# A change to a kernel

A Trainium2 kernel in Tile. Each change is traced through the code before it is run; then its result is given, and at the end why.

## The inputs

From the reference program:

~~~python
D_MODEL = 1024
BATCH = 1
SEQ = 1024
DEPTH = 2
GRID_W = 64
CTX_LEN = 256
HEAD_DIM = 64
MIX_HEADS = D_MODEL // HEAD_DIM
A_Q_HEADS = MIX_HEADS // 2
A_KV_HEADS = A_Q_HEADS // 4
B_Q_HEADS = MIX_HEADS - A_Q_HEADS
B_KV_HEADS = B_Q_HEADS // 4
WINDOW = 128
BLOCK = 128
NA_ROWS = 8
NA_COLS = 16
NA_QCOLS = 16
NA_KCOLS = NA_QCOLS + NA_COLS
C_HEADS = D_MODEL // (2 * HEAD_DIM)
C_V_DIM = 2 * HEAD_DIM
D_FF = 4 * D_MODEL
ROPE_THETA = 10000.0
EPS = 1e-6
A_QW = A_Q_HEADS * HEAD_DIM
A_KVW = A_KV_HEADS * HEAD_DIM
B_QW = B_Q_HEADS * HEAD_DIM
B_KVW = B_KV_HEADS * HEAD_DIM
EVEN_WIDTHS = (A_QW, A_KVW, A_KVW, B_QW, B_KVW, B_KVW)
EVEN_IN = A_QW + 2 * A_KVW + B_QW + 2 * B_KVW
EVEN_OUT = A_QW + B_QW
C_QKW = C_HEADS * 2 * HEAD_DIM
C_VW = C_HEADS * C_V_DIM
ODD_IN = 2 * C_QKW + C_VW
kernel_name = 'hybrid_dit_window_natten_diffattn'
_drawn_inputs = setup_inputs
def setup_inputs(seed: int = 0) -> dict:
    key = jax.random.key(seed)
    ks = jax.random.split(key, 22)
    n_even = (DEPTH + 1) // 2
    n_odd = DEPTH // 2
    def nrm(k, shape, s):
        return jax.random.normal(k, shape, jnp.float32) * s
    return {
        'x': nrm(ks[0], (BATCH, SEQ, D_MODEL), 1.0),
        'c': nrm(ks[1], (BATCH, D_MODEL), 1.0),
        'ctx': nrm(ks[2], (BATCH, CTX_LEN, D_MODEL), 1.0),
        'c_ctx': nrm(ks[3], (D_MODEL,), 1.0),
        'ada_w': nrm(ks[4], (DEPTH, D_MODEL, 6 * D_MODEL), 0.5 * D_MODEL ** -0.5),
        'ada_b': nrm(ks[5], (DEPTH, 6 * D_MODEL), 0.01),
        'norm1_g': 1.0 + nrm(ks[6], (DEPTH, D_MODEL), 0.05),
        'norm2_g': 1.0 + nrm(ks[7], (DEPTH, D_MODEL), 0.05),
        'even_w_in': nrm(ks[8], (n_even, D_MODEL, EVEN_IN), D_MODEL ** -0.5),
        'even_w_out': nrm(ks[9], (n_even, EVEN_OUT, D_MODEL), EVEN_OUT ** -0.5),
        'a_sink': nrm(ks[10], (n_even, A_Q_HEADS), 0.5),
        'b_rpb': nrm(ks[11], (n_even, B_Q_HEADS, 2 * NA_ROWS - 1, 2 * NA_COLS - 1), 0.1),
        'odd_w_in': nrm(ks[12], (n_odd, D_MODEL, ODD_IN), D_MODEL ** -0.5),
        'odd_w_out': nrm(ks[13], (n_odd, C_VW, D_MODEL), C_VW ** -0.5),
        'lam_q1': nrm(ks[14], (n_odd, HEAD_DIM), 0.1),
        'lam_k1': nrm(ks[15], (n_odd, HEAD_DIM), 0.1),
        'lam_q2': nrm(ks[16], (n_odd, HEAD_DIM), 0.1),
        'lam_k2': nrm(ks[17], (n_odd, HEAD_DIM), 0.1),
        'subln_g': 1.0 + nrm(ks[18], (n_odd, C_V_DIM), 0.05),
        'mlp_w1': nrm(ks[19], (DEPTH, D_MODEL, D_FF), D_MODEL ** -0.5),
        'mlp_w2': nrm(ks[20], (DEPTH, D_FF, D_MODEL), D_FF ** -0.5),
        'final_g': 1.0 + nrm(ks[21], (D_MODEL,), 0.05),
    }
def setup_inputs(seed=0):
    import zlib
    import numpy as np
    out = dict(_drawn_inputs(seed))
    spreads = {}
    factors = {'norm1_g': 6.887,
     'a_sink': 8.0,
     'b_rpb': 8.0,
     'lam_q1': 64.0,
     'lam_k1': 3.922,
     'lam_q2': 4.345,
     'subln_g': 7.004}
    for name, (base, spread) in spreads.items():
        noise = np.random.default_rng([zlib.crc32(name.encode()), seed]).standard_normal(out[name].shape)
        drawn = base * np.exp(spread * noise) if base else spread * noise
        out[name] = jnp.asarray(drawn.astype(out[name].dtype))
    for name, factor in factors.items():
        out[name] = (out[name] * factor).astype(out[name].dtype)
    return out
~~~

## The kernel

This version passes the check below. Parts that the changes do not touch are left out, as marked.

~~~python
import math
from contextlib import ExitStack
import numpy as np
import concourse.bass as bass
import concourse.tile as tile
from concourse import mybir
from concourse.masks import make_identity
from concourse._compat import with_exitstack
F32 = mybir.dt.float32
F32R = mybir.dt.float32r
AF = mybir.ActivationFunctionType
OP = mybir.AluOpType
AX = mybir.AxisListType
PSUM = bass.MemoryType.PSUM
DRAM = bass.MemoryType.DRAM
P = 128
D = 1024
NX = 1024
NC = 256
NT = NX + NC
KC = D // P
NFF = 32
EPS = 1e-6
BIG = 1e30
TILES = [(0, 512), (512, 512), (1024, 256)]
# ... lines 26 to 32 stand in the diff
SKEW2 = 1
COMB = 0
SHUF = [(i + 16) % 32 for i in range(32)]
def f32(ap):
    return ap.bitcast(F32)
class Pool:
    def __init__(self, tc, name, bufs=1, **kw):
        self.bufs = bufs if isinstance(bufs, dict) else {"": bufs}
        kw.setdefault("reuse_waits", "tile")
        if kw.get("space") == DRAM:
            del kw["reuse_waits"]
        self.cm = tc.tile_pool(name=name, bufs=1, **kw)
    def __enter__(self):
        self.pool = self.cm.__enter__()
        return self
    def __exit__(self, *a):
        return self.cm.__exit__(*a)
    def tile(self, shape, dtype, name, tag=None):
        tag = tag or name
        return self.pool.tile(shape, dtype, name=name, tag=tag, bufs=self.bufs.get(tag, self.bufs.get("", 1)))
@with_exitstack
def body(ctx: ExitStack, tc: tile.TileContext, ap):
    nc = tc.nc
    act, dve, pool, pe, sp = nc.scalar, nc.vector, nc.gpsimd, nc.tensor, nc.sync
    const = ctx.enter_context(Pool(tc, "const", 1))
# ... lines 58 to 67 stand in the diff
    ones = const.tile([P, P], F32, name="ones")
    pool.memset(ones, 1.0)
    mhalf = const.tile([P, 8], F32, name="mhalf")
    pool.memset(mhalf, -0.5)
    zero = const.tile([P, 1], F32, name="zero")
    pool.memset(zero, 0.0)
    def col_const(name, shape):
        t = const.tile(shape, F32, name=name)
        sp.dma_start(t, ap[name])
        return t
    cc = col_const("cc", [P, KC, 2])
    adab = col_const("ada_b", [P, 2, 48])
    n1g = col_const("norm1_g", [P, 2, KC])
    n2g = col_const("norm2_g", [P, 2, KC])
    subg = col_const("subln_g", [P, 1])
    sil = const.tile([P, KC, 32], F32, name="sil")
    pool.memset(sil, 0.0)
    se = small.tile([P, KC, 2], F32, name="se")
    act.activation(se, cc, AF.Exp, scale=-1.0)
    dve.tensor_scalar(se, se, 1.0, None, op0=OP.add)
    dve.reciprocal(se, se)
    dve.tensor_tensor(sil[:, :, 0:2], cc, se, op=OP.mult)
# ... lines 90 to 99 stand in the diff
                    "(k p) n -> p k n", p=P
                ),
            )
            for g in range(4):
                pe.matmul(
                    acc[32 * g : 32 * g + 32, :256],
                    lhsT=sil[:, half * 4 + g, :],
                    rhs=w[:, g, :],
                    start=(half == 0),
                    stop=(half == 1),
                    tile_position=(0, 32 * g),
                )
        sb = small.tile([P, 256], F32, name="adas")
        act.copy(sb, acc[:, :256])
        for b in range(2):
            pe.transpose(acc[:, 256 + b * P : 256 + b * P + P], sb[:, b * P : b * P + P], ident)
        red = small.tile([P, 2, 2], F32, name="adar")
        dve.tensor_reduce(
            red,
            acc[:, 256:512].rearrange("p (b g c) -> p b c g", b=2, g=4)[:, :, 0:2, :],
            axis=AX.X,
            op=OP.add,
        )
        dve.tensor_tensor(
            ada[layer][:, 2 * j : 2 * j + 2, :],
            red,
            adab[:, layer, 2 * j : 2 * j + 2].unsqueeze(2).to_broadcast([P, 2, 2]),
            op=OP.add,
        )
    def ada_gs(layer, gs, g, c0):
        dve.scalar_tensor_tensor(
            gs,
            ada[layer][:, c0 : c0 + KC, :],
            1.0,
            g[:, layer, :].unsqueeze(2).to_broadcast([P, KC, 2]),
            op0=OP.add,
            op1=OP.mult,
        )
    def wload(src, shape):
        st = wp.tile([P, 1024], F32, name="wst", tag="st")
        sp.dma_start(st, src)
        wh = wp.tile([P, 1024], F32R, name="wh", tag="wh")
        wl = wp.tile([P, 1024], F32R, name="wl", tag="wl")
        act.copy(wh, st)
        dve.tensor_tensor(wl, st, f32(wh), op=OP.subtract)
        return [w.rearrange("p (a b) -> p a b", b=shape) for w in (wh, wl)]
    def mm3(out, wh, wl, xh, xl, first, last):
        pe.matmul(out, lhsT=wh, rhs=xh, start=first, stop=False)
        pe.matmul(out, lhsT=wh, rhs=xl, start=False, stop=False)
        pe.matmul(out, lhsT=wl, rhs=xh, start=False, stop=last)
    def rstd_cols(ssq, nb):
        m = small.tile([P, 4], F32, name="ms")
        dve.tensor_scalar(m[:, :nb], ssq, 1.0 / D, EPS, op0=OP.mult, op1=OP.add)
# ... lines 153 to 155 left out
    def bcast(r, nb, psp, tag, sbp):
        dg = sbp.tile([P, 4, P], F32, name="dg", tag="tmp")
        for j in range(nb):
            dve.tensor_scalar(dg[:, j, :], ident, r[:, j : j + 1], None, op0=OP.mult)
        ps = psp.tile([P, 512], F32, name="rbp", tag=tag)
# ... lines 161 to 163 left out
        rb = sbp.tile([P, 512], F32, name="rb", tag="rb")
        act.copy(rb[:, : nb * P], ps[:, : nb * P])
        return rb
    def stats(h, w, psp, tag, sbp):
        nb = w // P
        acc = sbp.tile([P, 512], F32, name="sqa", tag="tmp")
        for k in range(KC):
            dst = acc if k == 0 else sbp.tile([P, 512], F32, name="sq", tag="tmp")
            act.activation(dst[:, :w], h[:, k, :w], AF.Square)
            if k:
                dve.tensor_tensor(acc[:, :w], acc[:, :w], dst[:, :w], op=OP.add)
        ps = psp.tile([P, 512], F32, name="sqt", tag=tag)
# ... lines 176 to 182 left out
    def modulate(t, h, rb, gs, layer, s0, y, sbp):
        w = TILES[t][1]
        c = 1 if t == 2 else 0
        yh, yl = y
        for k in range(KC):
            z = sbp.tile([P, 512], F32, name="z", tag="tmp")
            sh = ada[layer][:, s0 + k, c : c + 1]
            dve.scalar_tensor_tensor(
                z[:, :w], h[:, k, :w], gs[:, k, c : c + 1], rb[:, :w], op0=OP.mult, op1=OP.mult
            )
            act.activation(yh[:, k, :w], z[:, :w], AF.Identity, bias=sh)
            dve.scalar_tensor_tensor(
                yl[:, k, :w], z[:, :w], sh, f32(yh[:, k, :w]), op0=OP.add, op1=OP.subtract
            )
    def split(src, w, sbp):
        hi = sbp.tile([P, 512], F32R, name="hi", tag="tmp")
        lo = sbp.tile([P, 512], F32R, name="lo", tag="tmp")
        act.copy(hi[:, :w], src[:, :w])
        dve.tensor_tensor(lo[:, :w], src[:, :w], f32(hi[:, :w]), op=OP.subtract)
        return hi, lo
    def rope(ps, t, scale, tabs, sbp, grid=False):
        a, w = TILES[t]
        q = sbp.tile([P, 512], F32, name="q", tag="tmp")
# ... lines 206 to 216 left out
        cosT, sinT = tabs
        s = sbp.tile([P, 512], F32, name="s", tag="tmp")
        dve.stream_shuffle(s, q, mask=SHUF)
        pool.tensor_tensor(s, s, sinT[:, a : a + w], op=OP.mult)
        dve.tensor_tensor(q, q, cosT[:, a : a + w], op=OP.mult)
        r = sbp.tile([P, 512], F32, name="r", tag="tmp")
        dve.tensor_tensor(r, q, s, op=OP.add)
        return r
    def new_y(pl, t):
        w = TILES[t][1]
        return (
            pl.tile([P, KC, w], F32R, name=f"yh{t}"),
            pl.tile([P, KC, w], F32R, name=f"yl{t}"),
        )
    def proj(psp, W, y, w):
        ps = psp.tile([P, 512], F32, name="pj", tag="mm")
        for k in range(KC):
            mm3(ps[:, :w], W[0][:, k, :], W[1][:, k, :], y[0][:, k, :w], y[1][:, k, :w], k == 0, k == KC - 1)
        return ps
    def vproj(psp, Ws, y, b):
        ps = psp.tile([P, 512], F32, name="pv", tag="mm")
        sl = slice(b * P, b * P + P)
        for k in range(KC):
            wh, wl = (w[:, k % 4, :] for w in Ws[k // 4])
            yh, yl = y[0][:, k, sl], y[1][:, k, sl]
            pe.matmul(ps[:, :256], lhsT=yh, rhs=wh, start=(k == 0), stop=False)
# ... lines 243 to 251 stand in the diff
            for t in tiles:
                w = TILES[t][1]
                for i in range(GRP):
                    ps = proj(psp, W1[i], y[t], w)
                    r = sbp.tile([P, 512], F32, name="r", tag="tmp")
                    act.activation(r[:, :w], ps[:, :w], AF.Relu)
                    s = sbp.tile([P, 512], F32, name="s", tag="tmp")
                    dve.tensor_tensor(s[:, :w], r[:, :w], r[:, :w], op=OP.mult)
                    ah = sbp.tile([P, 512], F32R, name="ah")
                    al = sbp.tile([P, 512], F32R, name="al")
                    act.copy(ah[:, :w], s[:, :w])
                    dve.tensor_tensor(al[:, :w], s[:, :w], f32(ah[:, :w]), op=OP.subtract)
                    a[t, i] = (ah, al)
            for t in tiles:
                w = TILES[t][1]
                c = 1 if t == 2 else 0
                for blk in range(KC):
                    ps = psp.tile([P, 512], F32, name="m2", tag="mm")
                    for i in range(GRP):
                        ah, al = a[t, i]
                        mm3(
                            ps[:, :w],
                            W2[i][0][:, blk, :],
                            W2[i][1][:, blk, :],
                            ah[:, :w],
                            al[:, :w],
                            i == 0,
                            i == GRP - 1,
                        )
                    dve.scalar_tensor_tensor(
                        h[t][:, blk, :w],
                        ps[:, :w],
                        ada[layer][:, 40 + blk, c : c + 1],
                        h[t][:, blk, :w],
# ... lines 286 to 302 stand in the diff
        rb = bcast(r, w // P, psp, "mm", sbp)
        modulate(t, h, rb, gs, layer, s0, y, sbp)
    kst_pool = Pool(tc, "kst", 1)
# ... lines 306 to 322 stand in the diff
                act.activation(junk, xt, AF.Square, accum_out=ssq[:, j : j + 1])
                for half in range(2):
                    ps = ps0.tile([P, 512], F32, name="xtp", tag="aux")
# ... lines 326 to 373 stand in the diff
    with Pool(tc, "p1", {"": 1, "q": 6, "p": 8, "pT": 3, "bt": 5, "bm": 2, "nmask": 1}) as p1, Pool(tc, "ps1", {"sa": 2, "sc": 2, "pt": 2, "pv": 1, "mx": 1}, space=PSUM) as ps1:
        wmask = p1.tile([P, 384], F32, name="wmask")
        sp.dma_start(wmask, ap["wmask"])
        nsink = p1.tile([P, 8], F32, name="nsink")
        sp.dma_start(nsink, ap["a_sink"][:].unsqueeze(0).to_broadcast([P, 8]))
        dve.tensor_scalar(nsink, nsink, -1.0, None, op0=OP.mult)
        vna = p1.tile([P, 4, 4, P], F32, name="vna")
        for m in range(4):
            for rr in range(4):
                sp.dma_start(
# ... lines 384 to 397 stand in the diff
                out.append(two)
            return out
        def unit(g, q, qsel, band, nband, bias, vband, odst):
# ... lines 401 to 404 left out
            for i, hh in enumerate(HEAD_ORDER):
# ... lines 406 to 409 left out
                if band is not None:
                    S = ps1.tile([P, 512], F32, name="sa")
# ... lines 412 to 416 left out
                S = ps1.tile([P, 512], F32, name="sc")
                pe.matmul(S[:, :256], lhsT=qh, rhs=kst[g][:, NX:NT], start=True, stop=False)
                pe.matmul(S[:, :256], lhsT=ql, rhs=kst[g][:, NX:NT], start=False, stop=True)
# ... lines 420 to 447 left out
            pv = ps1.tile([P, 256], F32, name="pvp", tag="pv")
            vs = vband + [vt[:, 8 + j, g * 64 : g * 64 + 64] for j in range(2)]
            for ci, v in enumerate(vs):
                pt = ps1.tile([P, 512], F32, name="pt", tag="pt")
                for i in range(4):
                    pe.transpose(pt[:, i * P : i * P + P], prob[i][:, ci * P : ci * P + P], ident)
                pT = p1.tile([P, 512], F32, name="pT")
                act.copy(pT, pt)
                for s in range(2):
                    pe.matmul(
                        pv[64 * s : 64 * s + 64, :],
                        lhsT=v,
                        rhs=pT[:, 256 * s : 256 * s + 256],
# ... lines 461 to 464 left out
            for c in range(2):
                oh, ol, shp = odst(c)
                src = shp(pv[:, c * P : c * P + P])
                act.copy(oh, src)
                dve.tensor_tensor(ol, src, f32(oh), op=OP.subtract)
        fill = [(0, j) for j in range(8, 24)] + [(1, j) for j in range(24)]
        def filler():
            if fill:
                i, j = fill.pop(0)
                ada_piece(i, j, ps1, "mx")
# ... lines 475 to 492 stand in the diff
                        ada[0][:, 16 + blk, c : c + 1],
                        hc[:, :w],
# ... lines 495 to 504 stand in the diff
                    g,
                    q,
                    lambda x, j=j: x[:, j * P : j * P + P],
# ... lines 508 to 511 left out
                    lambda c, oh=oh, ol=ol, j=j: (
                        oh[:, c, j * P : j * P + P],
                        ol[:, c, j * P : j * P + P],
# ... lines 515 to 517 left out
                filler()
        out_proj0([2])
        for t in range(2):
# ... lines 521 to 527 stand in the diff
                    n = (b1 - b0) * P
                    qc = nb * P - a
                    oh, ol = oc[t, g]
                    unit(
# ... lines 532 to 537 left out
                        [vt[:, b, g * 64 : g * 64 + 64] for b in range(b0, b1)],
                        lambda c, oh=oh, ol=ol, qc=qc: (oh[:, c, qc : qc + P], ol[:, c, qc : qc + P], lambda x: x),
                    )
                    filler()
            nmask = p1.tile([P, 3, 384], F32, name="nmask")
# ... lines 543 to 549 stand in the diff
                    sp.dma_start(bt, ap["rpb"][4 * (g - 2) + hh, :, 4 - 4 * t : 16 - 4 * t, :])
                    rp.append(bt)
                for m in range(4):
                    k3 = kst[g][:, 0:NX].rearrange("p (r c) -> p r c", c=64)
                    c0 = NA_COL0[m]
                    sft = 16 + c0 - 16 * m
                    def bias(hh, m=m, rp=rp, sft=sft, nmask=nmask):
                        bm = p1.tile([P, 12, 32], F32, name="bm")
                        mm = nmask[:, (0 if m == 0 else 2 if m == 3 else 1), :]
                        pool.tensor_tensor(
                            bm,
                            mm.rearrange("p (r c) -> p r c", c=32),
# ... lines 562 to 565 left out
                    oh, ol = oc[t, g]
                    def odst(c, oh=oh, ol=ol, m=m):
                        v = lambda x: x[:, c, :].rearrange("p (i j) -> p i j", j=64)[:, :, 16 * m : 16 * m + 16]
                        return v(oh), v(ol), lambda x: x.rearrange("p (i j) -> p i j", j=16)
# ... lines 570 to 580 left out
            if t == 1:
                while fill:
                    filler()
# ... lines 584 to 596 stand in the diff
    hp.__enter__()
    yp.__enter__()
    psm = Pool(tc, "psm", 8, space=PSUM)
    psm.__enter__()
    h = {t: load_h(hp, t) for t in (2, 0, 1)}
    y = {t: new_y(yp, t) for t in (0, 2, 1)}
    pm = Pool(tc, "pm", MLP_BUFS)
    pm.__enter__()
    yn = {}
    def norm1(t):
        a, w = TILES[t]
# ... lines 608 to 617 stand in the diff
        sinT = p3.tile([P, NX], F32, name="sinT")
        sp.dma_start(cosT, ap["cosT"])
        sp.dma_start(sinT, ap["sinT"])
        for quart in range(4):
            Ws = [wload(ap["odd_v"][quart, i], 256) for i in range(2)]
            for b in range(10):
                t = 0 if b < 4 else (1 if b < 8 else 2)
# ... lines 625 to 631 stand in the diff
                for t in tiles:
                    a, w = TILES[t]
# ... lines 634 to 649 stand in the diff
        ld = p4.tile([P, 2], F32, name="ld")
        for i in range(2):
            dve.tensor_tensor(lv[:, 2 * i, :], lv[:, 2 * i, :], lv[:, 2 * i + 1, :], op=OP.mult)
            dve.tensor_reduce(ld[:, i : i + 1], lv[:, 2 * i, :], axis=AX.X, op=OP.add)
        act.activation(ld, ld, AF.Exp)
        nlam = p4.tile([P, 1], F32, name="nlam")
        dve.tensor_tensor(nlam, ld[:, 1:2], ld[:, 0:1], op=OP.subtract)
        dve.tensor_scalar(nlam, nlam, -LAM_INIT, None, op0=OP.add)
        gcol = p4.tile([P, 1], F32, name="gcol")
        dve.tensor_scalar(gcol, subg, 1.0 - LAM_INIT, None, op0=OP.mult)
        def out_proj_blk(t, blk):
# ... lines 661 to 673 stand in the diff
            pr = []
            for m in range(2):
                p = p4.tile([P, NT], F32, name="p")
                m3 = small.tile([P, 3], F32, name="m3")
                for ci, (c0, cw) in enumerate(((0, 512), (512, 512), (1024, 256))):
                    S = ps4.tile([P, 512], F32, name="s")
                    for n in range(2):
                        pe.matmul(
                            S[:, :cw],
                            lhsT=q[n][:, m, sl],
                            rhs=kt[:, m, c0 : c0 + cw],
# ... lines 685 to 699 left out
                act.activation(p, p, AF.Exp, bias=nm, scale=-1.0, accum_out=s2[:, m : m + 1])
                pr.append(p)
            return sl, s2, pr
        def stage_b(t, hd, v, sl, s2, pr):
            kap = small.tile([P, 1], F32, name="kap")
            dve.reciprocal(kap, s2[:, 1:2])
            dve.scalar_tensor_tensor(kap, kap, nlam, s2[:, 0:1], op0=OP.mult, op1=OP.mult)
            if COMB == 0:
                dve.scalar_tensor_tensor(pr[0], pr[1], kap, pr[0], op0=OP.mult, op1=OP.add)
            elif COMB == 1:
                act.activation(pr[1], pr[1], AF.Copy, scale=kap)
                pool.tensor_tensor(pr[0], pr[0], pr[1], op=OP.add)
            else:
                dve.tensor_scalar(pr[1], pr[1], kap, None, op0=OP.mult)
                pool.tensor_tensor(pr[0], pr[0], pr[1], op=OP.add)
            pv = ps4.tile([P, P], F32, name="pv", tag="pv")
            for c0, cn in ((0, 4), (4, 4), (8, 2)):
                pt = ps4.tile([P, 512], F32, name="pt", tag="pt")
                for j in range(cn):
                    c = c0 + j
                    pe.transpose(pt[:, j * P : j * P + P], pr[0][:, c * P : c * P + P], ident)
                pT = p4.tile([P, 512], F32, name="pT")
                act.copy(pT[:, : cn * P], pt[:, : cn * P])
                for j in range(cn):
                    c = c0 + j
                    pe.matmul(
                        pv, lhsT=pT[:, j * P : j * P + P], rhs=v[:, c, :], start=(c == 0), stop=(c == 9)
                    )
            return t, hd, sl, s2, pv
        def stage_c(t, hd, sl, s2, pv):
            sq = p4.tile([P, P], F32, name="sq")
            ss = small.tile([P, 1], F32, name="ss")
            act.activation(sq, pv, AF.Square, accum_out=ss)
            e = small.tile([P, 1], F32, name="e")
            dve.tensor_scalar(e, s2[:, 0:1], s2[:, 0:1], EPS, op0=OP.mult, op1=OP.mult)
# ... lines 735 to 737 left out
            o = p4.tile([P, P], F32, name="o")
            dve.tensor_scalar(o, pv, r, None, op0=OP.mult)
            ot = ps4.tile([P, 512], F32, name="ot", tag="pt")
            pe.transpose(ot[:, :P], o, ident)
            oh, ol = oc[t, hd]
            act.activation(oh[:, sl], ot[:, :P], AF.Copy, scale=gcol)
            dve.scalar_tensor_tensor(
                ol[:, sl], ot[:, :P], gcol, f32(oh[:, sl]), op0=OP.mult, op1=OP.subtract
# ... lines 746 to 754 left out
        for t in range(2):
            a = TILES[t][0]
            for hd in range(8):
                oc[t, hd] = tuple(op_.tile([P, 512], F32R, name=n) for n in ("oh", "ol"))
                kt = p4.tile([P, 2, NT], F32R, name="kt")
# ... lines 760 to 775 stand in the diff
                        out_proj_blk(0, hd)
            if t == 1:
                while pending or pend2:
                    push(None)
        for blk in range(KC):
            out_proj_blk(1, blk)
    o_cm.__exit__(None, None, None)
    hp = Pool(tc, "hp1", 1)
    yp = Pool(tc, "yp1", 1)
    psm = Pool(tc, "psm1", 8, space=PSUM)
    pm = Pool(tc, "pm1", MLP_BUFS)
    for x in (hp, yp, psm, pm):
        x.__enter__()
    h = {t: load_h(hp, t) for t in range(2)}
    y = {t: new_y(yp, t) for t in range(2)}
    p6 = Pool(tc, "p6", {"": 2, "fg": 1})
    p6.__enter__()
    fg = p6.tile([P, D], F32, name="fg")
    sp.dma_start(fg, ap["final_g"][:].unsqueeze(0).to_broadcast([P, D]))
    def final(t):
        for j in range(4):
            ss = small.tile([P, 2], F32, name="fss")
            pss = []
            for half in range(2):
                ps = psm.tile([P, 512], F32, name="ft", tag="mm")
                pss.append(ps)
                for k in range(4):
                    pe.transpose(ps[:, k * P : k * P + P], h[t][:, half * 4 + k, j * P : j * P + P], ident)
                sq = p6.tile([P, 512], F32, name="fsq")
                act.activation(sq, ps, AF.Square, accum_out=ss[:, half : half + 1])
            s1 = small.tile([P, 1], F32, name="fs1")
            dve.tensor_tensor(s1, ss[:, 0:1], ss[:, 1:2], op=OP.add)
            r = rstd_cols(s1, 1)
            o = p6.tile([P, D], F32, name="fo")
            for half in range(2):
                sl = slice(half * 512, half * 512 + 512)
# ... lines 812 to 819 stand in the diff
    t = np.arange(NX)
    row = (t // 64).astype(np.float32)
    col = (t % 64).astype(np.float32)
    inv = (np.float32(10000.0) ** (-np.arange(16, dtype=np.float32) / np.float32(16))).astype(np.float32)
# ... lines 824 to 829 left out
    cosT = np.ascontiguousarray(np.tile(cos.T, (2, 1)))
    sinT = np.ascontiguousarray(np.tile((sin * sign).T, (2, 1)))
# ... lines 832 to 835 left out
    for t in range(2):
        for ci, m in enumerate((0, 1, 3)):
# ... lines 838 to 845 left out
    return {"cosT": cosT, "sinT": sinT, "wmask": wmask, "nmask": nmask.reshape(P, 6, 384)}
def _blocks(w):
    k, n = w.shape
# ... lines 849 to 853 left out
def _columns(v, n):
    return np.ascontiguousarray(np.moveaxis(v.reshape(v.shape[:-1] + (n, P)), -1, 0))
def layout(i):
# ... lines 857 to 864 left out
    a = {
        "x": np.ascontiguousarray(np.asarray(i["x"])[0]),
        "ctx": np.ascontiguousarray(np.asarray(i["ctx"])[0]),
        "cc": np.ascontiguousarray(
            np.stack([np.asarray(i["c"])[0], np.asarray(i["c_ctx"])], axis=-1).reshape(KC, P, 2).transpose(1, 0, 2)
# ... lines 870 to 872 left out
        "norm1_g": _columns(np.asarray(i["norm1_g"]), KC),
        "norm2_g": _columns(np.asarray(i["norm2_g"]), KC),
# ... lines 875 to 908 left out
~~~

## The check

Each version is built for the chip and then run in the instruction-level simulator with its race detector on. The run must end, and the outputs must be finite and agree with the reference within bounds. A version can fail by a data race, a semaphore race, a deadlock, NaN or inf, wrong values, a read of memory that it has not written, or a refusal by the build. The simulator fills memory that was never written with NaN and refuses most reads of bytes that still belong to an earlier tile. Tile gives a tile its slot at its first write; tiles of one tag take their slots in the order in which the code first writes them, while other ready work may be reordered; a deadlock over slots is found when the kernel is built.

## Change 1, to the kernel above

~~~diff
--- before.py
+++ after.py
@@ -26,7 +26,7 @@
 LAM_INIT = 0.8 - 0.6 * math.exp(-0.3)
 HEAD_ORDER = (0, 2, 1, 3)
 NA_COL0 = (0, 8, 24, 32)
-XF = 4
+XG = 2
 MLP_BUFS = {"": 1, "tmp": 4, "ah": 6, "al": 6}
 GRP = 2
 SKEW = 1
@@ -58,10 +58,11 @@
     small = ctx.enter_context(Pool(tc, "small", {"": 5, "adas": 2, "adar": 2}))
     wp = ctx.enter_context(Pool(tc, "w", {"st": 3, "wh": 4, "wl": 4}, side="right"))
     dram = ctx.enter_context(Pool(tc, "dram", 1, space=DRAM))
-    hD = dram.tile([P, KC, NT], F32, name="hD")
-    qD = dram.tile([2, D, NT], F32, name="qD")
-    kD = dram.tile([2, D, NT], F32, name="kD")
-    vD = dram.tile([NT, D], F32, name="vD")
+    hD = [dram.tile([P, KC, w], F32, name=f"hD{t}") for t, (_, w) in enumerate(TILES)]
+    qD0 = [[dram.tile([2, 256, w], F32, name=f"qD{t}{g}") for g in range(4)] for t, (_, w) in enumerate(TILES)]
+    qD1 = [[dram.tile([2, P, w], F32, name=f"rD{t}{i}") for i in range(KC)] for t, (_, w) in enumerate(TILES[:2])]
+    kD = [dram.tile([2, P, NT], F32, name=f"kD{i}") for i in range(KC)]
+    vD = [dram.tile([NT, 256], F32, name=f"vD{i}") for i in range(4)]
     nvD = dram.tile([NX, P], F32, name="nvD")
     ident = const.tile([P, P], F32, name="ident")
     make_identity(nc, ident)
@@ -90,10 +91,10 @@
     ada = [const.tile([P, 48, 2], F32, name=f"ada{i}") for i in range(2)]
     gs1 = [const.tile([P, KC, 2], F32, name=f"gs1_{i}") for i in range(2)]
     gs2 = [const.tile([P, KC, 2], F32, name=f"gs2_{i}") for i in range(2)]
-    def ada_piece(layer, j, psp, tag):
+    def ada_piece(layer, j, psp, tag, wsrc=None):
         acc = psp.tile([P, 512], F32, name="acc", tag=tag)
         for half in range(2):
-            w = wp.tile([P, 4, 256], F32, name="adaw", tag="st")
+            w = (wsrc or wp).tile([P, 4, 256], F32, name="adaw", tag="st")
             sp.dma_start(
                 w,
                 ap["ada_w"][layer, half * 512 : half * 512 + 512, j * 256 : j * 256 + 256].rearrange(
@@ -243,9 +244,9 @@
             pe.matmul(ps[:, :256], lhsT=yh, rhs=wl, start=False, stop=False)
             pe.matmul(ps[:, :256], lhsT=yl, rhs=wh, start=False, stop=(k == KC - 1))
         return ps
-    def mlp(layer, fs, tiles, h, y, psp, sbp):
-        for f0 in range(fs[0], fs[1], GRP):
-            grp = range(f0, f0 + GRP)
+    def mlp(layer, g, tiles, h, y, psp, sbp):
+        if True:
+            grp = range(g * GRP, g * GRP + GRP)
             W1 = [wload(ap["mlp_w1"][layer, f], P) for f in grp]
             W2 = [wload(ap["mlp_w2"][layer, f * P : f * P + P, :], P) for f in grp]
             a = {}
@@ -286,17 +287,28 @@
                         op0=OP.mult,
                         op1=OP.add,
                     )
-    def mlp_phase(layer, first, rest, h, y, psp, sbp, after_first):
+    def mlp_phase(layer, first, rest, h, y, psp, sbp, after):
+        ng = NFF // GRP
+        run = lambda g, tiles: mlp(layer, g, tiles, h, y, psp, sbp)
+        norm = lambda t: norm_mod(layer, t, h[t], gs2[layer], 24, y[t], psp, sbp)
         for t in first:
-            norm_mod(layer, t, h[t], gs2[layer], 24, y[t], psp, sbp)
-        mlp(layer, (0, XF), first, h, y, psp, sbp)
+            norm(t)
+        run(0, first)
         for t in rest:
-            norm_mod(layer, t, h[t], gs2[layer], 24, y[t], psp, sbp)
-        mlp(layer, (0, XF), rest, h, y, psp, sbp)
-        mlp(layer, (XF, NFF - XF), list(first) + list(rest), h, y, psp, sbp)
-        mlp(layer, (NFF - XF, NFF), [0], h, y, psp, sbp)
-        after_first()
-        mlp(layer, (NFF - XF, NFF), [t for t in list(first) + list(rest) if t], h, y, psp, sbp)
+            norm(t)
+        for g in range(1, XG):
+            run(g, first)
+        for g in range(XG):
+            run(g, rest)
+        for g in range(XG, ng - XG):
+            run(g, first + rest)
+        order = sorted(first + rest)
+        for i, t in enumerate(order):
+            for g in range(ng - XG, ng):
+                run(g, [t])
+                if i and g == ng - XG:
+                    after(order[i - 1])
+        after(order[-1])
     def norm_mod(layer, t, h, gs, s0, y, psp, sbp):
         w = TILES[t][1]
         r = stats(h, w, psp, "mm", sbp)
@@ -306,17 +318,19 @@
     kst_p = kst_pool.__enter__()
     kst = [kst_p.tile([P, NT], F32R, name=f"kst{g}") for g in range(4)]
     vt = kst_p.tile([P, 10, 256], F32, name="vt")
-    with Pool(tc, "p0", {"": 1, "tmp": 6}) as p0, Pool(tc, "ps0", {"mm": 6, "aux": 2}, space=PSUM) as ps0:
-        cosT = p0.tile([P, NX], F32, name="cosT")
-        sinT = p0.tile([P, NX], F32, name="sinT")
-        y = [new_y(p0, t) for t in range(3)]
-        hs = []
-        for t, (a, w) in enumerate(TILES):
+    with ExitStack() as es:
+        ps0 = es.enter_context(Pool(tc, "ps0", {"mm": 6, "aux": 2}, space=PSUM))
+        p0 = es.enter_context(Pool(tc, "p0", {"": 1, "tmp": 6}))
+        pa = Pool(tc, "pa", {"": 12})
+        pa.__enter__()
+        y = [None] * 3
+        def load_x(t, stp):
+            a, w = TILES[t]
             nb = w // P
             h = p0.tile([P, KC, 512], F32, name="h", tag="h")
             ssq = small.tile([P, 4], F32, name="ssq")
             for j in range(nb):
-                xt = wp.tile([P, 1024], F32, name="xt", tag="st")
+                xt = stp.tile([P, 1024], F32, name="xt", tag="st")
                 src = ap["ctx"][j * P : j * P + P, :] if t == 2 else ap["x"][a + j * P : a + j * P + P, :]
                 sp.dma_start(xt, src)
                 junk = p0.tile([P, 1024], mybir.dt.bfloat16, name="junk")
@@ -326,48 +340,60 @@
                     for k in range(4):
                         kk = half * 4 + k
                         pe.transpose(ps[:, k * P : k * P + P], xt[:, kk * P : kk * P + P], ident)
-                    dve.tensor_copy(
+                    act.copy(
                         h[:, half * 4 : half * 4 + 4, j * P : j * P + P], ps.rearrange("p (k n) -> p k n", k=4)
                     )
-            sp.dma_start(hD[:, :, a : a + w], h[:, :, :w])
+            sp.dma_start(hD[t], h[:, :, :w])
             r = rstd_cols(ssq[:, :nb], nb)
             rb = bcast(r, nb, ps0, "aux", p0)
-            if t == 0:
-                for j in range(8):
-                    ada_piece(0, j, ps0, "mm")
-                ada_gs(0, gs1[0], n1g, 8)
-                sp.dma_start(cosT, ap["cosT"])
-                sp.dma_start(sinT, ap["sinT"])
+            return h, rb
+        h, rb = load_x(0, pa)
+        y[0] = new_y(p0, 0)
+        cosT = p0.tile([P, NX], F32, name="cosT")
+        sinT = p0.tile([P, NX], F32, name="sinT")
+        for j in range(8):
+            ada_piece(0, j, ps0, "mm", pa)
+        ada_gs(0, gs1[0], n1g, 8)
+        Wk = wload(ap["even_qk"][4], P)
+        modulate(0, h, rb, gs1[0], 0, 0, y[0], p0)
+        sp.dma_start(cosT, ap["cosT"])
+        sp.dma_start(sinT, ap["sinT"])
+        pa.__exit__(None, None, None)
+        p0b = es.enter_context(Pool(tc, "p0b", 1))
+        for t in (2, 1):
+            y[t] = new_y(p0b, t)
+        for t in (1, 2):
+            h, rb = load_x(t, wp)
             modulate(t, h, rb, gs1[0], 0, 0, y[t], p0)
         def store_k(g0, hi, lo, a, w):
             for j in range(2):
                 sp.dma_start(f32(kst[g0 + j])[0:64, a : a + w], f32(hi)[64 * j : 64 * j + 64, :w])
                 sp.dma_start(f32(kst[g0 + j])[64:128, a : a + w], f32(lo)[64 * j : 64 * j + 64, :w])
-        def qk_block(blk, is_k, head0, roped):
-            W = wload(ap["even_qk"][blk], P)
-            for t, (a, w) in enumerate(TILES):
+        def qk_block(blk, is_k, head0, roped, tiles, W=None):
+            W = W or wload(ap["even_qk"][blk], P)
+            for t in tiles:
+                a, w = TILES[t]
                 ps = proj(ps0, W, y[t], w)
                 r = rope(ps, t, 1.0 if is_k else -0.125, (cosT, sinT) if roped else None, p0, not (is_k or roped))
                 hi, lo = split(r, w, p0)
                 if is_k:
                     store_k(head0, hi, lo, a, w)
                 else:
-                    sp.dma_start(qD[0, head0 * 64 : head0 * 64 + P, a : a + w], f32(hi)[:, :w])
-                    sp.dma_start(qD[1, head0 * 64 : head0 * 64 + P, a : a + w], f32(lo)[:, :w])
-        if True:
-            qk_block(4, True, 0, True)
-            qk_block(9, True, 2, False)
-            Ws = [wload(ap["even_v"][i], 256) for i in range(2)]
-            for b in range(10):
-                t = 0 if b < 4 else (1 if b < 8 else 2)
-                ps = vproj(ps0, Ws, y[t], b - TILES[t][0] // P)
-                act.copy(vt[:, b, :], ps[:, :256])
-                if b < 8:
-                    sp.dma_start(nvD[b * P : b * P + P, :], vt[:, b, P : 2 * P])
-            for i in range(4):
-                qk_block(i, False, 2 * i, True)
-            for i in range(4):
-                qk_block(5 + i, False, 8 + 2 * i, False)
+                    r0 = head0 % 4 * 64
+                    for n, x in enumerate((hi, lo)):
+                        sp.dma_start(qD0[t][head0 // 4][n, r0 : r0 + P, :], f32(x)[:, :w])
+        qk_block(4, True, 0, True, range(3), Wk)
+        qk_block(9, True, 2, False, range(3))
+        Ws = [wload(ap["even_v"][i], 256) for i in range(2)]
+        for b in range(10):
+            t = 0 if b < 4 else (1 if b < 8 else 2)
+            ps = vproj(ps0, Ws, y[t], b - TILES[t][0] // P)
+            act.copy(vt[:, b, :], ps[:, :256])
+            if b < 8:
+                sp.dma_start(nvD[b * P : b * P + P, :], vt[:, b, P : 2 * P])
+        for tiles in ((2, 0), (1,)):
+            for i in range(8):
+                qk_block(i if i < 4 else i + 1, False, 2 * i, i < 4, tiles)
     oc = {}
     o_cm = Pool(tc, "o0", {"oh": 5, "ol": 5, "hc": 2}, side="right")
     op_ = o_cm.__enter__()
@@ -384,14 +410,14 @@
                     vna[rr * 32 : rr * 32 + 32, m, :, :],
                     nvD.rearrange("(rg rr c) d -> rr c rg d", rg=4, rr=4)[rr, NA_COL0[m] : NA_COL0[m] + 32, :, :],
                 )
-        def load_q(g, a, w):
+        def load_q(g, tt):
+            w = TILES[tt][1]
             out = []
             for pr in range(2):
                 two = []
                 for n in range(2):
                     t = p1.tile([P, 2, 512], F32R, name="q", tag="q")
-                    r0 = (4 * g + 2 * pr) * 64
-                    src = qD[n, r0 : r0 + P, a : a + w].rearrange("(h d) n -> d h n", d=64)
+                    src = qD0[tt][g][n, pr * P : pr * P + P, :].rearrange("(h d) n -> d h n", d=64)
                     sp.dma_start(f32(t)[0:64, :, :w], src)
                     sp.dma_start(f32(t)[64:128, :, :w], src)
                     two.append(t)
@@ -475,18 +501,18 @@
         def new_o(t, g):
             oc[t, g] = tuple(op_.tile([P, 2, TILES[t][1]], F32R, name=n) for n in ("oh", "ol"))
             return oc[t, g]
-        def out_proj0(tiles):
+        def out_proj0(tiles, tags=("mx",)):
             for blk in range(KC):
                 W = wload(ap["even_w_out"][blk], P)
                 for t in tiles:
                     a, w = TILES[t]
                     c = 1 if t == 2 else 0
                     hc = op_.tile([P, 512], F32, name="hc")
-                    sp.dma_start(hc[:, :w], hD[:, blk, a : a + w])
-                    ps = ps1.tile([P, 512], F32, name="op", tag="mx")
-                    for k in range(KC):
+                    sp.dma_start(hc[:, :w], hD[t][:, blk, :])
+                    ps = ps1.tile([P, 512], F32, name="op", tag=tags[blk % len(tags)])
+                    for k in range(KC - 1, -1, -1):
                         oh, ol = (x[:, k % 2, :] for x in oc[t, k // 2])
-                        mm3(ps[:, :w], W[0][:, k, :], W[1][:, k, :], oh, ol, k == 0, k == KC - 1)
+                        mm3(ps[:, :w], W[0][:, k, :], W[1][:, k, :], oh, ol, k == KC - 1, k == 0)
                     dve.scalar_tensor_tensor(
                         hc[:, :w],
                         ps[:, :w],
@@ -495,10 +521,10 @@
                         op0=OP.mult,
                         op1=OP.add,
                     )
-                    sp.dma_start(hD[:, blk, a : a + w], hc[:, :w])
+                    sp.dma_start(hD[t][:, blk, :], hc[:, :w])
         for g in range(4):
             new_o(2, g)
-            q = load_q(g, NX, NC)
+            q = load_q(g, 2)
             for j in range(2):
                 oh, ol = oc[2, g]
                 unit(
@@ -521,7 +547,7 @@
             a = TILES[t][0]
             for g in range(2):
                 new_o(t, g)
-                q = load_q(g, a, 512)
+                q = load_q(g, t)
                 for nb in range(4 * t, 4 * t + 4):
                     b0, b1 = max(0, nb - 1), min(8, nb + 2)
                     off = (b0 - (nb - 1)) * P
@@ -543,7 +569,7 @@
             sp.dma_start(nmask, ap["nmask"][:, 3 * t : 3 * t + 3, :])
             for g in range(2, 4):
                 new_o(t, g)
-                q = load_q(g, a, 512)
+                q = load_q(g, t)
                 rp = []
                 for hh in range(4):
                     bt = p1.tile([P, 12, 48], F32, name="bt")
@@ -584,13 +610,13 @@
                 ada_gs(0, gs2[0], n2g, 32)
                 ada_gs(1, gs1[1], n1g, 8)
                 ada_gs(1, gs2[1], n2g, 32)
-            out_proj0([t])
+            out_proj0([t], ("mx", "sa", "sc") if t == 1 else ("mx",))
     kst_pool.__exit__(None, None, None)
     o_cm.__exit__(None, None, None)
     def load_h(pl, t):
         a, w = TILES[t]
         x = pl.tile([P, KC, w], F32, name=f"h{t}")
-        sp.dma_start(x, hD[:, :, a : a + w])
+        sp.dma_start(x, hD[t])
         return x
     hp = Pool(tc, "hp", 1)
     yp = Pool(tc, "yp", 1)
@@ -608,10 +634,8 @@
         yn[t] = new_y(yp, t)
         norm_mod(1, t, h[t], gs1[1], 0, yn[t], psm, pm)
         if t < 2:
-            sp.dma_start(hD[:, :, a : a + w], h[t])
-    mlp_phase(0, [0, 2], [1], h, y, psm, pm, lambda: norm1(0))
-    norm1(1)
-    norm1(2)
+            sp.dma_start(hD[t], h[t])
+    mlp_phase(0, [0, 2], [1], h, y, psm, pm, norm1)
     pm.__exit__(None, None, None)
     with Pool(tc, "p3", {"": 1, "tmp": 8}) as p3:
         cosT = p3.tile([P, NX], F32, name="cosT")
@@ -625,7 +649,7 @@
                 ps = vproj(psm, Ws, yn[t], b - TILES[t][0] // P)
                 v = p3.tile([P, 512], F32, name="v", tag="tmp")
                 act.copy(v[:, :256], ps[:, :256])
-                sp.dma_start(vD[b * P : b * P + P, quart * 256 : quart * 256 + 256], v[:, :256])
+                sp.dma_start(vD[quart][b * P : b * P + P, :], v[:, :256])
         for is_k, tiles in ((True, (0, 1, 2)), (False, (0,)), (False, (1,))):
             for i in range(KC):
                 W = wload(ap["odd_qk"][i + (8 if is_k else 0)], P)
@@ -634,16 +658,15 @@
                     ps = proj(psm, W, yn[t], w)
                     r = rope(ps, t, 1.0 if is_k else -0.125, (cosT, sinT), p3)
                     hi, lo = split(r, w, p3)
-                    dst = kD if is_k else qD
-                    sp.dma_start(dst[0, i * P : i * P + P, a : a + w], f32(hi)[:, :w])
-                    sp.dma_start(dst[1, i * P : i * P + P, a : a + w], f32(lo)[:, :w])
+                    for n, x in enumerate((hi, lo)):
+                        sp.dma_start(kD[i][n, :, a : a + w] if is_k else qD1[t][i][n], f32(x)[:, :w])
     psm.__exit__(None, None, None)
     yp.__exit__(None, None, None)
     hp.__exit__(None, None, None)
     o_cm = Pool(tc, "o1", {"oh": 12, "ol": 12, "hc": 2}, side="right")
     op_ = o_cm.__enter__()
     oc = {}
-    with Pool(tc, "p4", {"": 1, "kt": 2, "v": 2, "qt": 4, "p": 8, "pT": 4, "sq": 2, "o": 2}) as p4, Pool(tc, "ps4", {"s": 3, "pt": 2, "pv": 2, "mx": 1}, space=PSUM) as ps4:
+    with Pool(tc, "p4", {"": 1, "kt": 2, "v": 2, "qt": 4, "p": 8, "pT": 4, "sq": 2, "o": 2}) as p4, Pool(tc, "ps4", {"s": 4, "pt": 2, "pv": 2}, space=PSUM) as ps4:
         lv = p4.tile([P, 4, 64], F32, name="lv")
         for i, n in enumerate(("lam_q1", "lam_k1", "lam_q2", "lam_k2")):
             sp.dma_start(lv[:, i, :], ap[n][:].unsqueeze(0).to_broadcast([P, 64]))
@@ -661,13 +684,13 @@
             W = wload(ap["odd_w_out"][blk], P)
             a = TILES[t][0]
             hc = op_.tile([P, 512], F32, name="hc")
-            sp.dma_start(hc, hD[:, blk, a : a + 512])
-            ps = ps4.tile([P, 512], F32, name="op", tag="mx")
-            for k in range(KC):
+            sp.dma_start(hc, hD[t][:, blk, :])
+            ps = ps4.tile([P, 512], F32, name="op", tag="s")
+            for k in range(KC - 1, -1, -1):
                 oh, ol = oc[t, k]
-                mm3(ps, W[0][:, k, :], W[1][:, k, :], oh, ol, k == 0, k == KC - 1)
+                mm3(ps, W[0][:, k, :], W[1][:, k, :], oh, ol, k == KC - 1, k == 0)
             dve.scalar_tensor_tensor(hc, ps, ada[1][:, 16 + blk, 0:1], hc, op0=OP.mult, op1=OP.add)
-            sp.dma_start(hD[:, blk, a : a + 512], hc)
+            sp.dma_start(hD[t][:, blk, :], hc)
         def stage_a(kt, q, b):
             sl = slice(b * P, b * P + P)
             s2 = small.tile([P, 2], F32, name="s2")
@@ -760,16 +783,16 @@
                 q = []
                 for n in range(2):
                     qt = p4.tile([P, 2, 512], F32R, name="qt")
-                    src = qD[n, hd * P : hd * P + P, a : a + 512].rearrange("(m d) n -> d m n", d=64)
+                    src = qD1[t][hd][n].rearrange("(m d) n -> d m n", d=64)
                     sp.dma_start(f32(qt)[0:64, :, :], src)
                     sp.dma_start(f32(qt)[64:128, :, :], src)
                     q.append(qt)
                     sp.dma_start(
                         f32(kt)[64 * n : 64 * n + 64, :, :],
-                        kD[n, hd * P : hd * P + P, :].rearrange("(m d) n -> d m n", d=64),
+                        kD[hd][n].rearrange("(m d) n -> d m n", d=64),
                     )
                 v = p4.tile([P, 10, P], F32, name="v")
-                sp.dma_start(v, vD[:, hd * P : hd * P + P].rearrange("(b p) d -> p b d", p=P))
+                sp.dma_start(v, vD[hd // 2][:, hd % 2 * P : hd % 2 * P + P].rearrange("(b p) d -> p b d", p=P))
                 for b in range(4):
                     push((t, hd, v, *stage_a(kt, q, b)))
                     if t == 1 and b == 3:
@@ -812,8 +835,7 @@
                 dve.scalar_tensor_tensor(o[:, sl], pss[half], r[:, 0:1], fg[:, sl], op0=OP.mult, op1=OP.mult)
             row = TILES[t][0] + j * P
             sp.dma_start(ap["out"][row : row + P, :], o)
-    mlp_phase(1, [0], [1], h, y, psm, pm, lambda: final(0))
-    final(1)
+    mlp_phase(1, [0], [1], h, y, psm, pm, final)
     for x in (p6, pm, psm, yp, hp):
         x.__exit__(None, None, None)
 def _constants():
~~~

### Trace

1. The diff, hunk by hunk.
 - `XF = 4` becomes `XG = 2`, counted in groups.
 - DRAM `hD`, `qD`, `kD`, `vD` become lists per tile, group, head or quarter.
 - `ada_piece` gains `wsrc`.
 - `mlp` takes one group, and `mlp_phase` reorders the groups and calls `after(t)`.
 - Phase 0 gets pools `pa` (12 slots of tag "st") and `p0b`, `load_x`, an evacuation by `act.copy`, and a new q-block order.
 - `load_q`, `out_proj0` and `load_h` use the new names. `out_proj0` runs k downwards and, for t=1, uses PSUM tags "mx", "sa", "sc".
 - In phase 4, `ps4` goes from s:3 + mx:1 to s:4, `op` moves from tag "mx" to tag "s", k runs downwards, and loads use `qD1`, `kD`, `vD`.
 - The last call passes `final`.

2. Do the DRAM indices agree? For i=0..3 the block is i, and for i=4..7 it is i+1=5..8, with head0=2i=0..14. That matches the old `8 + 2 * i`. The write goes to `qD0[t][head0 // 4]`, row 0 or 128. The reader takes `qD0[tt][g][n, pr * P : ...]`, rows 0 and 128, so group 3 holds heads 12..15. All three t are covered by `((2, 0), (1,))`. `qD1[t][i][n]` is [128, w] for t=0,1, and block i is head hd. `vD[hd // 2]` with columns `hd % 2 * P` equals old column hd*128. Each is written in the loop before its reader.

3. Phase 0 space. `p0` per partition: cosT and sinT 8 KiB, y0 32, h 16, junk 2, tmp 12, rb 2, so 72 KiB. `pa` is 12 × 4 = 48 KiB. `p0b` is y1 32 + y2 16 = 48 KiB, opened after `pa.__exit__`. The peak is 120 KiB, as the old p0 had (8+80+16+2+12+2). PSUM stays at 6+2 banks.

4. Can `pa` stall? It carries 4 `xt` and 16 `adaw`, 20 tiles over 12 slots, and each is released by transposes, an activation or matmuls that precede later needs. `h` and `rb` have one slot each. `modulate(0, ...)` is coded before `load_x(1, wp)`, so the earlier reader comes first. `Wk` holds one of four wh slots while block 9 and two `Ws` take the other three; the next block reuses `Wk`'s slot after its projection. ScalarE may read PSUM and write SBUF, so the moved copy is legal. Nothing blocks here.

5. MLP coverage: ng=16. Tiles 0 and 2 run groups 0,1; tile 1 runs 0,1; all run 2..13; then each tile in order 0,1,2 runs 14,15. Every tile sees each group once. `after(0)` comes after tile 1's group 14, by which point tile 0's `y` has no reader left, so `yn[0]` can take its slot. `ah` needs at most 3×2=6 slots, which is the pool's count. In layer 1, `final(0)` follows tile 0's last group.

6. `out_proj0` downwards: the first matmul is k=7 with `first` true, and the last is k=0 with `last` true, so the group is opened once and closed once. For t=1, "sa" and "sc" are used after the units of t=1 in code order, each result is consumed by one VectorE op, and the 8 banks of `ps1` are unchanged. With `oh` at 5 slots, the four tiles of t are all last read by that t's projection, which the code places before later needs beyond one. No cycle.

7. Phase 4: how many `oh` slots are needed? `oc[t, hd]` makes 8 tiles for t=0 and 8 for t=1, 16 of tag "oh" (and "ol") over 12 slots. Slots 1..8 go to t=0 and 9..12 to (1,0)..(1,3). Tile (1,4) is the 13th and must take a t=0 slot.

8. When is a t=0 slot free? `out_proj_blk(0, blk)` reads `oc[t, k]` for all eight k, so every t=0 tile is read by blk 0..7. The calls are `if t == 1 and b == 3: ... out_proj_blk(0, hd)`, one per head. Block 7 is coded at (t=1, hd=7, b=3). Thus (1,4) can be written only once block 7's matmuls have run, though the code places them some 15 units later. Reversing k changes none of this, as all eight k are still read.

9. How did the version before manage this? Its `op` used tag "mx", which nothing else in `ps4` uses. Blocks 4..7 need only t=0 outputs, weights, `hc` and the "mx" bank, so as ready work they could move ahead of the attention units of heads 4..7. Slots for (1,4) then came free.

10. Does the new tag keep that freedom? Now `tag="s"` shares slots with `S = ps4.tile([P, 512], F32, name="s")`. Tiles of one tag are first written in code order. So block 7's `op` cannot be first written before all S tiles of (1,7,0..3), and block 4's not before those of (1,4,0..3).

11. Can those S tiles be written while (1,4) waits? Each unit uses two `p` tiles out of 8 slots, so stage_a runs at most about four units ahead of stage_b. stage_b needs a `pv` (2 slots) and `pt` (2 slots). stage_c of unit (1,4,0) puts `ot` into tag "pt" and waits at `act.activation(oh[:, sl], ot[:, :P], ...)` for the 13th slot, keeping that `pt` slot. The following unit's stage_c holds or waits for the other `pt` slot and also waits on the same `oh`. stage_b then gets no `pt`, its `p` tiles stay held, and stage_a stops a few units past (1,4,0). The S tiles of (1,7,3) are 15 units past it, out of reach.

12. The cycle is therefore: `oh` of (1,4) → release of a t=0 `oh` → block 7's `op` → S of (1,7,3) → `p` slots → stage_b and `pt` → stage_c of (1,4,0) → `oh` of (1,4). The fourth "s" bank does not open it. Lines 685-699 and 746-754 are left out, but they cannot remove block 7's read of t=0 tiles or the order within tag "s".

13. Weighing: the DRAM splits, phase 0, and MLP reorder check out. The cycle of step 12 holds on any schedule that keeps tag order, and it is a slot cycle, so the build should meet it before any simulation. The forecast is a deadlock.

Verdict before the run: it deadlocks (chance of passing: 8 in 100).

### Result

The version deadlocked.

~~~text
DeadlockException: Deadlock detected!
Tile v_23133 (needed by I-23134, InstDMACopy from kernel.py::795) is waiting for a slot of tag 'v' (without tag= or offset=, a tile's tag is its name) of pool 'p4' (bufs=2); all of that tag's slots are held by v_22373, v_22753.
Tile oh_22362 (needed by I-22622, InstActivation from kernel.py::766) is waiting for a slot of tag 'oh' (without tag= or offset=, a tile's tag is its name) of pool 'o1' (bufs=12); all of that tag's slots are held by oh_18144, oh_18427, oh_18772, oh_19117, oh_19462, oh_19807, oh_20152, oh_20497, oh_20842, oh_21222, oh_21602, oh_21982.
Tile pt_22795 (needed by I-22796, InstMatmult from kernel.py::743) is waiting for a slot of tag 'pt' (without tag= or offset=, a tile's tag is its name) of pool 'ps4' (bufs=2); all of that tag's slots are held by ot_22620, ot_22703.
Tile wh_24016 (needed by I-24018, InstTensorCopy from kernel.py::144) is waiting for a slot of tag 'wh' (without tag= or offset=, a tile's tag is its name) of pool 'w' (bufs=4); all of that tag's slots are held by wh_23469, wh_23849, wh_23946, wh_23981.
Tile e_23373 (needed by I-23374, InstTensorScalarPtr from kernel.py::757) is waiting for a slot of tag 'e' (without tag= or offset=, a tile's tag is its name) of pool 'small' (bufs=5); all of that tag's slots are held by e_22910, e_22993, e_23076, e_23207, e_23290.
Tile hc_23950 (needed by I-23951, InstDMACopy from kernel.py::687) is waiting for a slot of tag 'hc' (without tag= or offset=, a tile's tag is its name) of pool 'o1' (bufs=2); all of that tag's slots are held by hc_23473, hc_23853.
Tile wst_24119 (needed by I-24120, InstDMACopy from kernel.py::141) is waiting for a slot of tag 'st' of pool 'w' (bufs=3); all of that tag's slots are held by wst_24014, wst_24049, wst_24084.
[cut]
~~~

## Trying a fix

Step 12 found it: `oh_22362` is tile (1,4), and its twelve holders are t=0's eight and (1,0) to (1,3). `hc_23473` and `hc_23853` belong to blocks 6 and 7. Coding all eight blocks before head 4 supplies the releases and keeps four "s" banks.

~~~diff
--- before.py
+++ after.py
@@ -796,6 +796,6 @@
                 for b in range(4):
                     push((t, hd, v, *stage_a(kt, q, b)))
-                    if t == 1 and b == 3:
-                        out_proj_blk(0, hd)
+                    if t == 1 and hd < 4 and b >= 2:
+                        out_proj_blk(0, 2 * hd + b - 2)
             if t == 1:
                 while pending or pend2:
~~~

Heads 0 to 3 now issue blocks 0 to 7 once each. In tag "s", block 7's `op` precedes every S of head 4, so the t=0 tiles can be released without (1,4). No space changes. The risk is reading (0,7) before its last write; the instruction numbers place stage_c two pushes behind, which b=2 covers. A fault hidden in the later MLP phase remains possible. Chance of passing: 86 in 100.

The patched version passed the check.

The run confirms that the moved calls break the cycle; the patched version was not run on a chip. The patch cures the fault for the check and keeps tag "s" with four banks. It gives up the spread of t=0 projections over heads 4 to 7. The two-push lag of stage_c was inferred from instruction numbers, since `push` is left out. Giving `op` a tag of its own is another place to mend, but "s" at 4, "pt" at 2 and "pv" at 2 take all eight PSUM banks, so one of them would have to give a bank back.

## Why change 1 failed

By the stated Tile rule, tiles of one tag are first written in code order, so a tile that frees slots must not stand behind tiles whose first writes wait for those slots, directly or through other slots. In the kernel before, `op` had tag "mx" to itself, and the t=0 projections did not queue behind S. With the shared tag, their place in the code decides.

On a chip. The build stops while the instructions are being ordered, so no program exists and nothing reaches a chip.

The trace in hindsight. The forecast was right. Steps 7, 8 and 10 decided it.

Step 11 is false in "stage_a runs at most about four units ahead of stage_b". The combining `scalar_tensor_tensor` precedes the `pt` transposes and is the last reader of `pr[1]`, so a blocked unit can keep one `p`, not two. With the `hc` holders being blocks 6 and 7, block 5 had likely finished, which needs the S tiles of (1,5,3).

That also makes "stage_a stops a few units past (1,4,0)" too short, since (1,5,3) is 7 units past it. The conclusion stands: `pt_22795` fits stage_b of (1,4,3), and (1,7,3) lies 12 units past that, while `p` has 8 slots and each blocked unit keeps at least one.

The `ot` pair holding "pt" fits step 11's other half. Step 9's account of blocks moving ahead is inference. The patched version passed with tag "s" still shared, so the sharing alone does not close the cycle.

To carry over. When a tile moves to a tag shared with another stream, check whether its use releases a slot that the other stream's tiles coded before it wait for, directly or through other slots; code order within the tag can then close a cycle.
